# Latent/FNet phase: the middle-token term of the token transform moved from a one-row fp32 matmul to a 128-row fp32r matmul with a high part and a low part

A Trainium2 kernel in raw Bass, reviewed for correctness before it was run.

## The reference

~~~python
import jax, jax.numpy as jnp
from jax import lax
import numpy as np
D_MODEL = 1024
BATCH = 1
SEQ = 1024
DEPTH = 2
DEC_BATCH = 1
DEC_SEQ = 512
PAST_LEN = 128
GRID_W = 64
NA_HEADS = 8
NA_HEAD_DIM = 64
NA_WIN_ROWS = 8
NA_WIN_COLS = 16
NA_W = NA_HEADS * NA_HEAD_DIM
CONV_CH = 512
CONV_WIDTH = 31
MLA_HEADS = 8
MLA_NOPE = 64
MLA_ROPE = 32
MLA_V = 64
Q_LORA = 256
KV_LORA = 128
ROPE_THETA = 10000.0
ATTN_BLOCK = 128
MLA_W = MLA_HEADS * MLA_V
FNET_GROUPS = 4
FNET_GROUP_DIM = 128
FNET_W = FNET_GROUPS * FNET_GROUP_DIM
PLE_DIM = 256
EPS = 1e-6
N_EVEN = (DEPTH + 1) // 2
N_ODD = DEPTH // 2
EVEN_SPLITS = (NA_W, NA_W, NA_W, NA_W, CONV_CH, CONV_CH, CONV_CH)
ODD_SPLITS = (Q_LORA, KV_LORA, MLA_ROPE, MLA_W, FNET_W, FNET_W)
EVEN_IN = sum(EVEN_SPLITS)
ODD_IN = sum(ODD_SPLITS)
kernel_name = "hybrid_natten_conformer_mla_fnet_encoder"
def _split(z, sizes):
    idx = [int(c) for c in np.cumsum(sizes)[:-1]]
    return jnp.split(z, idx, axis=-1)
def _rmsnorm(x, g):
    xf = x.astype(jnp.float32)
    y = xf * lax.rsqrt(jnp.mean(xf * xf, axis=-1, keepdims=True) + EPS)
    return (y * g.astype(jnp.float32)).astype(x.dtype)
def _layernorm(x, g, b):
    xf = x.astype(jnp.float32)
    mu = jnp.mean(xf, axis=-1, keepdims=True)
    var = jnp.mean(jnp.square(xf - mu), axis=-1, keepdims=True)
    y = (xf - mu) * lax.rsqrt(var + EPS)
    return (y * g.astype(jnp.float32) + b.astype(jnp.float32)).astype(x.dtype)
def _rope(x, cos, sin):
    xf = x.astype(jnp.float32)
    x1, x2 = jnp.split(xf, 2, axis=-1)
    return jnp.concatenate([x1 * cos - x2 * sin, x2 * cos + x1 * sin], axis=-1).astype(x.dtype)
def _na_indices(rows):
    kh = min(NA_WIN_ROWS, rows)
    r = np.arange(rows)
    rs = np.clip(r - kh // 2, 0, rows - kh)
    key_r = rs[:, None] + np.arange(kh)[None, :]
    c = np.arange(GRID_W)
    cs = np.clip(c - NA_WIN_COLS // 2, 0, GRID_W - NA_WIN_COLS)
    key_c = cs[:, None] + np.arange(NA_WIN_COLS)[None, :]
    idx = (key_r[:, None, :, None] * GRID_W + key_c[None, :, None, :]).reshape(rows, GRID_W, kh * NA_WIN_COLS)
    dr = key_r - r[:, None] + NA_WIN_ROWS - 1
    dc = key_c - c[:, None] + NA_WIN_COLS - 1
    return (jnp.asarray(idx, jnp.int32), jnp.asarray(dr, jnp.int32), jnp.asarray(dc, jnp.int32))
def _neighbourhood_attention(q, k, v, rpb):
    b, s, h, dh = q.shape
    rows = s // GRID_W
    idx, dr, dc = _na_indices(rows)
    n_keys = idx.shape[-1]
    scale = NA_HEAD_DIM ** -0.5
    q_rows = jnp.moveaxis(q.reshape(b, rows, GRID_W, h, dh), 1, 0)
    def row(args):
        q_r, idx_r, dr_r = args
        kg = jnp.take(k, idx_r, axis=1)
        vg = jnp.take(v, idx_r, axis=1)
        bias = rpb[:, dr_r[None, :, None], dc[:, None, :]].reshape(h, GRID_W, n_keys)
        sc = jnp.einsum('bwhd,bwlhd->bhwl', q_r, kg).astype(jnp.float32) * scale + bias.astype(jnp.float32)[None]
        a = jax.nn.softmax(sc, axis=-1).astype(v.dtype)
        return jnp.einsum('bhwl,bwlhd->bwhd', a, vg)
    out = lax.map(row, (q_rows, idx, dr))
    return jnp.moveaxis(out, 0, 1).reshape(b, s, h * dh)
def _mla_attention(qn, qr, kn, kr, v):
    b, s, h, _ = qn.shape
    nb = s // ATTN_BLOCK
    scale = (MLA_NOPE + MLA_ROPE) ** -0.5
    qn_b = jnp.moveaxis(qn.reshape(b, nb, ATTN_BLOCK, h, MLA_NOPE), 1, 0)
    qr_b = jnp.moveaxis(qr.reshape(b, nb, ATTN_BLOCK, h, MLA_ROPE), 1, 0)
    def blk(args):
        qn_i, qr_i = args
        sc = (jnp.einsum('bqhd,bkhd->bhqk', qn_i, kn)
              + jnp.einsum('bqhr,bkr->bhqk', qr_i, kr)).astype(jnp.float32) * scale
        a = jax.nn.softmax(sc, axis=-1).astype(v.dtype)
        return jnp.einsum('bhqk,bkhd->bqhd', a, v)
    out = lax.map(blk, (qn_b, qr_b))
    return jnp.moveaxis(out, 0, 1).reshape(b, s, h * MLA_V)
def _even_mixer(h, w_in, rpb, dw_w, dw_b, cln_g, cln_b, w_out):
    b, s, _ = h.shape
    z = h @ w_in
    q, k, v, g_a, u_a, u_b, g_b = _split(z, EVEN_SPLITS)
    shp = (b, s, NA_HEADS, NA_HEAD_DIM)
    a_out = _neighbourhood_attention(q.reshape(shp), k.reshape(shp), v.reshape(shp), rpb)
    a_out = a_out * jax.nn.silu(g_a)
    u = u_a * jax.nn.sigmoid(u_b)
    u = lax.conv_general_dilated(u, dw_w[:, None, :], window_strides=(1,),
                                 padding=[(CONV_WIDTH // 2, CONV_WIDTH // 2)],
                                 dimension_numbers=('NWC', 'WIO', 'NWC'),
                                 feature_group_count=CONV_CH) + dw_b
    u = jax.nn.silu(_layernorm(u, cln_g, cln_b)) * jax.nn.silu(g_b)
    return jnp.concatenate([a_out, u], axis=-1) @ w_out
def _odd_mixer(h, w_in, q_norm_g, kv_norm_g, w_uq, w_ukv, w_out):
    b, s, _ = h.shape
    z = h @ w_in
    c_q, c_kv, k_rope, g_c, f_in, g_d = _split(z, ODD_SPLITS)
    pos = jnp.arange(s, dtype=jnp.float32)
    inv_freq = ROPE_THETA ** (-jnp.arange(0, MLA_ROPE, 2, dtype=jnp.float32) / MLA_ROPE)
    ang = pos[:, None] * inv_freq[None, :]
    cos, sin = jnp.cos(ang), jnp.sin(ang)
    q = (_rmsnorm(c_q, q_norm_g) @ w_uq).reshape(b, s, MLA_HEADS, MLA_NOPE + MLA_ROPE)
    qn, qr = q[..., :MLA_NOPE], q[..., MLA_NOPE:]
    qr = _rope(qr, cos[:, None, :], sin[:, None, :])
    kv = (_rmsnorm(c_kv, kv_norm_g) @ w_ukv).reshape(b, s, MLA_HEADS, MLA_NOPE + MLA_V)
    kn, vv = kv[..., :MLA_NOPE], kv[..., MLA_NOPE:]
    kr = _rope(k_rope, cos, sin)
    c_out = _mla_attention(qn, qr, kn, kr, vv) * jax.nn.silu(g_c)
    f = f_in.reshape(b, s, FNET_GROUPS, FNET_GROUP_DIM).astype(jnp.float32)
    f = jnp.fft.fft2(f, axes=(1, 3), norm='ortho').real.reshape(b, s, FNET_W).astype(h.dtype)
    d_out = f * jax.nn.silu(g_d)
    return jnp.concatenate([c_out, d_out], axis=-1) @ w_out
def _trunk(x, p, g_pre, g_post, w_ple, w_ple_gate,
           w_in_e, rpb, dw_w, dw_b, cln_g, cln_b, w_out_e,
           w_in_o, q_norm_g, kv_norm_g, w_uq, w_ukv, w_out_o):
    for i in range(DEPTH):
        h = _rmsnorm(x, g_pre[i])
        j = i // 2
        if i % 2 == 0:
            o = _even_mixer(h, w_in_e[j], rpb[j], dw_w[j], dw_b[j], cln_g[j], cln_b[j], w_out_e[j])
        else:
            o = _odd_mixer(h, w_in_o[j], q_norm_g[j], kv_norm_g[j], w_uq[j], w_ukv[j], w_out_o[j])
        x = x + _rmsnorm(o, g_post[i])
        x = x + jax.nn.sigmoid(x @ w_ple_gate[i]) * (p[i] @ w_ple[i])
    return x
def setup_inputs(seed: int = 0) -> dict:
    key = jax.random.key(seed)
    ks = jax.random.split(key, 24)
    f32 = jnp.float32
    def nrm(k, shape, fan_in):
        return jax.random.normal(k, shape, f32) * (fan_in ** -0.5)
    def gain(k, shape):
        return 1.0 + 0.02 * jax.random.normal(k, shape, f32)
    return {
        "x_prompt": jax.random.normal(ks[0], (BATCH, SEQ, D_MODEL), f32),
        "x_sample": jax.random.normal(ks[1], (DEC_BATCH, DEC_SEQ, D_MODEL), f32),
        "p_prompt": jax.random.normal(ks[2], (DEPTH, BATCH, SEQ, PLE_DIM), f32),
        "p_sample": jax.random.normal(ks[3], (DEPTH, DEC_BATCH, DEC_SEQ, PLE_DIM), f32),
        "g_pre": gain(ks[4], (DEPTH, D_MODEL)),
        "g_post": gain(ks[5], (DEPTH, D_MODEL)),
        "w_ple": nrm(ks[6], (DEPTH, PLE_DIM, D_MODEL), PLE_DIM),
        "w_ple_gate": nrm(ks[7], (DEPTH, D_MODEL, D_MODEL), D_MODEL),
        "w_in_e": nrm(ks[8], (N_EVEN, D_MODEL, EVEN_IN), D_MODEL),
        "rpb": 0.1 * jax.random.normal(ks[9], (N_EVEN, NA_HEADS, 2 * NA_WIN_ROWS - 1, 2 * NA_WIN_COLS - 1), f32),
        "dw_w": nrm(ks[10], (N_EVEN, CONV_WIDTH, CONV_CH), CONV_WIDTH),
        "dw_b": 0.02 * jax.random.normal(ks[11], (N_EVEN, CONV_CH), f32),
        "cln_g": gain(ks[12], (N_EVEN, CONV_CH)),
        "cln_b": 0.02 * jax.random.normal(ks[13], (N_EVEN, CONV_CH), f32),
        "w_out_e": nrm(ks[14], (N_EVEN, NA_W + CONV_CH, D_MODEL), NA_W + CONV_CH),
        "w_in_o": nrm(ks[15], (N_ODD, D_MODEL, ODD_IN), D_MODEL),
        "q_norm_g": gain(ks[16], (N_ODD, Q_LORA)),
        "kv_norm_g": gain(ks[17], (N_ODD, KV_LORA)),
        "w_uq": nrm(ks[18], (N_ODD, Q_LORA, MLA_HEADS * (MLA_NOPE + MLA_ROPE)), Q_LORA),
        "w_ukv": nrm(ks[19], (N_ODD, KV_LORA, MLA_HEADS * (MLA_NOPE + MLA_V)), KV_LORA),
        "w_out_o": nrm(ks[20], (N_ODD, MLA_W + FNET_W, D_MODEL), MLA_W + FNET_W),
    }
def reference(x_prompt, x_sample, p_prompt, p_sample, g_pre, g_post, w_ple, w_ple_gate,
              w_in_e, rpb, dw_w, dw_b, cln_g, cln_b, w_out_e,
              w_in_o, q_norm_g, kv_norm_g, w_uq, w_ukv, w_out_o):
    y_prompt = _trunk(x_prompt, p_prompt, g_pre, g_post, w_ple, w_ple_gate,
                      w_in_e, rpb, dw_w, dw_b, cln_g, cln_b, w_out_e,
                      w_in_o, q_norm_g, kv_norm_g, w_uq, w_ukv, w_out_o)
    y_sample = _trunk(x_sample, p_sample, g_pre, g_post, w_ple, w_ple_gate,
                      w_in_e, rpb, dw_w, dw_b, cln_g, cln_b, w_out_e,
                      w_in_o, q_norm_g, kv_norm_g, w_uq, w_ukv, w_out_o)
    return (y_prompt, y_sample)
_drawn_inputs = setup_inputs
def setup_inputs(seed=0):
    import zlib
    import numpy as np
    out = dict(_drawn_inputs(seed))
    spreads = {}
    factors = {'g_post': 2.951,
     'rpb': 3.265,
     'cln_g': 3.467,
     'cln_b': 3.714,
     'q_norm_g': 8.0,
     'kv_norm_g': 8.0}
    for name, (base, spread) in spreads.items():
        noise = np.random.default_rng([zlib.crc32(name.encode()), seed]).standard_normal(out[name].shape)
        drawn = base * np.exp(spread * noise) if base else spread * noise
        out[name] = __import__('jax').numpy.asarray(drawn.astype(out[name].dtype))
    for name, factor in factors.items():
        out[name] = (out[name] * factor).astype(out[name].dtype)
    return out
~~~

## The kernel before

This version passed the check below.

Parts that the change does not touch are left out, as marked.

~~~python
import math
from contextlib import ExitStack
import concourse.bass as bass
from concourse import mybir
import numpy as np
F32 = mybir.dt.float32
F32R = mybir.dt.float32r
ALU = mybir.AluOpType
ACT = mybir.ActivationFunctionType
AX = mybir.AxisListType
P = 128
D = 1024
SEQS = (1024, 512)
TOK = sum(SEQS)
NT = TOK // P
NB = TOK // 512
KC = D // P
HALF = 512
HEADS = 8
DH = 64
ROPE = 32
PLE = 256
GRID = 64
TAPS = 31
PAD = TAPS // 2
EPS = 1e-6
BIG = 1e30
PAIRCOLS = KC * HALF
QCOLS = PAIRCOLS // 4
PAIRS = ["u0", "u1", "q", "v", "k", "ga", "gb",
# ... lines 31 to 34 left out
WALL = [n for n in PAIRS if n[:2] != "o7"] + ["lat", "gc", "f", "gd"]
PIDX = {n: i for i, n in enumerate(PAIRS)}
QBASE = [4 * i for i in range(len(PAIRS) + 1)]
THREE = ((0, 0), (0, 1), (1, 0))
class Ctx:
# ... lines 40 to 54 left out
    def sem(self, name):
        s = self.nc.alloc_semaphore(name=name)
        self.sems.append(s)
        return s
    def dram(self):
        d = lambda name, *shape: self.nc.dram_tensor(name, list(shape), F32).ap()
# ... lines 61 to 83 left out
    def sb(self, name, shape, dt=F32):
        return self.stack.enter_context(self.nc.sbuf_tensor(name, shape, dt))
ROWS_BYTES = 2 * KC * TOK * 4
EARLY = 204064
OP_ROWS = 177856
PLE_AT = 214720
SUMS_AT = 229056
# ... lines 91 to 142 left out
UOFF = (PAD, PAD + 512, 2 * PAD + 1024)
UW = 3 * PAD + TOK
CW = PAD + TOK
PADS = ((0, UOFF[0]), (UOFF[0] + SEQS[0], UOFF[2]), (UOFF[2] + SEQS[1], UW))
# ... lines 147 to 165 left out
FM_ORDER = [(c, b) for c in range(4) for b in range(NB)]
U_ORDER = [(2 * cc + s, b) for cc in range(2) for b in range(NB) for s in range(2)]
U_FIRST = [(c, 0) for c in range(4)] + [(2 * cc + s, b) for cc in range(2) for b in (1, 2) for s in range(2)]
def in_even(g, na, os):
# ... lines 170 to 190 left out
    GROUPS = [(k, b) for b in range(NB) for k in range(KC)]
    GROUP_AT = {(0, k): [KC // 2 + k] for k in range(KC // 2)}
# ... lines 193 to 199 left out
    ps = st.enter_context(nc.psum_tensor("ie_ps", [P, 6, HALF], F32))
    ps_n = st.enter_context(nc.psum_tensor("ie_ps_n", [P, 2, HALF], F32))
# ... lines 202 to 215 left out
    U = len(kinds)
# ... lines 217 to 228 left out
    SUM_LOADS = [18, 30, 33, 42, 45, 54]
    CONV_IN, CONV_LAG = [8, 12, 18, 24], 2
# ... lines 231 to 248 left out
    SCALE = {"q": DH ** -0.5, "v": 0.5, "k": 1.0}
# ... lines 250 to 568 left out
NG = NT // 2
class Pipeline:
    CREDITS = {"scored": 0, "minned": 2, "exped": 0, "turned": 3, "hi": 0, "lo": 2, "weighed": NG + 1,
# ... lines 572 to 583 left out
J = 2 * NT
DRAIN = 10
# ... lines 586 to 615 left out
COLTYPE = (0, 1, 1, 2)
NA_T = 12
NA_U = 6
NA_TILE = [(2, cb) for cb in range(4)] + [(b, cb) for cb in range(4) for b in range(2)]
NA_QPOS = [4 * b + cb for b, cb in NA_TILE]
NA_KEYS = [3 if b < 2 else 2 for b, cb in NA_TILE]
# ... lines 622 to 668 left out
def natten(g, even, rows, os):
    nc = g.nc
    with ExitStack() as st:
# ... lines 672 to 675 left out
        T = [even.T, sb("table", [P, 2, 3, 384])[:]]
# ... lines 677 to 679 left out
        K = [even.K, sb("k", [P, TOK], F32R)[:]]
        vraw = sb("v_raw", [P, 24, P])
        V = sb("v", [P, 2, 24, P], F32R)
        S = sb("s", [P, 3, 384])
        PT = [sb("pt_hi", [P, 2, 6, P], F32R), sb("pt_lo", [P, 2, 6, P], F32R)]
# ... lines 685 to 688 left out
        ps_s = st.enter_context(nc.psum_tensor("na_ps_s", [P, 2, HALF], F32))
        ps_t = st.enter_context(nc.psum_tensor("na_ps_t", [P, 2, 2, HALF], F32))
        ps_pv = st.enter_context(nc.psum_tensor("na_ps_pv", [P, HALF], F32))
        ps_back = st.enter_context(nc.psum_tensor("na_ps_back", [P, HALF], F32))
        sem = lambda n: g.sem("na_" + n)
        qk_in, xt_in = [even.qk_in, sem("qk_in1")], [even.xt_in, sem("xt_in1")]
        QK_IN = 16 * 3
# ... lines 696 to 701 left out
        NTILES, NPAIRS = HEADS * NA_T, HEADS * NA_U
# ... lines 703 to 789 left out
        def _(pe):
            def scores(j):
# ... lines 792 to 802 left out
                pe.matmul(dst, Q1[s][:, q:q + P], keys, start=True, stop=False)
                pe.matmul(dst, Q2[s][:, q:q + P], keys, start=False, stop=True).then_inc(scored, 1)
            def turn(j):
                u, a = j // 2, j % 2
# ... lines 807 to 860 left out
        def _(act):
# ... lines 862 to 866 left out
            def high(u):
# ... lines 868 to 870 left out
                n = chunks(u) * P
                act.copy(PT[0][:, u % 2, 0:2 * chunks(u)].rearrange("p (a c) k -> p a (c k)", a=2), ps_t[:, u % 2, :, 0:n]).then_inc(hi, 1)
            def copy(u):
                act.wait_ge(weighed, u + 1)
                if u >= 2:
                    act.wait_ge(back, u - 1)
                act.copy(pv_sb[:, u % 2], ps_pv[:, 0:256]).then_inc(copied, 1)
            for u in range(NPAIRS + 3):
                for a in range(2):
# ... lines 880 to 886 left out
        def _(dve):
            def minimum(j):
# ... lines 889 to 897 left out
                dve.tensor_tensor_reduce(S[:, j % 3, 0:P * n], ps_s[:, j % 2, 0:P * n], tab, -1.0, 3e38, ALU.add, ALU.min,
                                         mins[:, j % 3:j % 3 + 1]).then_inc(minned, 1)
            def low(u):
                dve.wait_ge(hi, u + 1)
                n = chunks(u) * P
# ... lines 903 to 933 left out
class OutRows:
# ... lines 935 to 969 left out
    def first_high(self, act):
        act.wait_ge(self.side_in[0], 32)
        for a in range(2):
            act.copy(self.g.XT[0][:, 2 * a:2 * a + 2, 0:HALF], self.block(a)).then_inc(self.hi, 2)
    def first_low(self, dve):
        for a in range(2):
# ... lines 976 to 978 left out
class Ple:
# ... lines 980 to 1002 left out
    def split_weights(self, pool, c):
        hi, lo = self.w[c]
        pool.wait_ge(self.w_in, 16 * (c + 1))
        pool.tensor_tensor(hi[:], self.w_raw[:], self.g.zero[:, 0:1].broadcast_to([P, 2 * HALF]), ALU.add).then_inc(self.w_split, 1)
        pool.wait_ge(self.w_split, 2 * c + 1)
        pool.tensor_tensor(lo[:], self.w_raw[:], hi[:].bitcast(F32), ALU.subtract).then_inc(self.w_split, 1)
    def split_rows(self, pool, u):
        hi, lo = [x[:, u % 2] for x in self.p]
        pool.wait_ge(self.p_in[u % 2], 16 * (u // 2 + 1))
        if u >= 2:
            pool.wait_ge(self.mm, u - 1)
        pool.tensor_tensor(hi, self.p_raw[:, u % 2], self.g.zero[:, 0:1].broadcast_to([P, PLE]), ALU.add).then_inc(self.p_split, 1)
        pool.wait_ge(self.p_split, 2 * u + 1)
        pool.tensor_tensor(lo, self.p_raw[:, u % 2], hi.bitcast(F32), ALU.subtract).then_inc(self.p_split, 1)
LEAD = 3
SPLITS = [("side", t) for t in range(LEAD + 1)] + [("main", 0)] + [
    x for t in range(NT) for x in (("main", t + 1), ("side", t + LEAD + 1)) if x[1] < NT]
def out_proj(g, l, rows, ple):
# ... lines 1021 to 1023 left out
    with ExitStack() as st:
# ... lines 1025 to 1032 left out
        ps = st.enter_context(nc.psum_tensor(pre + "ps", [P, 8, HALF], F32))
# ... lines 1034 to 1048 left out
        TURNS = 2 * NT if l == 0 else NT
# ... lines 1050 to 1053 left out
        def _(sp):
# ... lines 1055 to 1070 left out
            for i in range(NT + lag):
# ... lines 1072 to 1075 left out
                if i == 3:
                    sp.dma_start(gpost[:], g.g_post[l:l + 1, :].broadcast_to([P, D])).then_inc(gpost_in, 16)
                if i == 6:
                    ple.load_weights(sp, 0)
# ... lines 1080 to 1136 left out
        def _(act):
            def half_hi(kind, t):
# ... lines 1139 to 1142 left out
                else:
                    act.wait_ge(turned, turn(kind, t))
                    src = half_at(kind, t)
                act.copy(g.XT[0][:, k0:k0 + 4, t * P:(t + 1) * P], src.rearrange("p (k c) -> p k c", c=P)).then_inc(hi, 1)
            def split_hi(t):
                act.wait_ge(turned, TURNS + t + 1)
                act.copy(g.XT[0][:, :, t * P:(t + 1) * P], full_at(t).rearrange("p (k c) -> p k c", c=P)).then_inc(hi, 1)
            def evict(t):
                src = product_at(t)
                act.wait_ge(mm_done, t + 1)
                if t >= 2:
                    act.wait_ge(stored[t % 2], 16 * (t // 2))
                act.copy(ost[:, t % 2], src).then_inc(staged, 1)
                act.wait_ge(staged, t + 1)
                act.activation(src, src, ACT.Square, accum_out=ss[:, 0, t:t + 1]).then_inc(squared, 1)
# ... lines 1158 to 1266 left out
def gate(g, l, ple, od, os, spent):
# ... lines 1268 to 1270 left out
    with ExitStack() as st:
# ... lines 1272 to 1280 left out
        ps_p = st.enter_context(nc.psum_tensor(pre + "ps_p", [P, 2, HALF], F32))
        ps = st.enter_context(nc.psum_tensor(pre + "ps", [P, 2, HALF], F32))
        ps_t = st.enter_context(nc.psum_tensor(pre + "ps_t", [P, 2, D], F32))
# ... lines 1284 to 1288 left out
        U = 2 * NT
# ... lines 1290 to 1292 left out
        def copy_h(act, t):
            act.wait_ge(turned, t + 1)
            act.copy(od.rows[:, :, t * P:(t + 1) * P], ps_t[:, t % 2].rearrange("p (k c) -> p k c", c=P)).then_inc(copied, 1)
        def turn_h(pe, v):
            pe.wait_ge(h_rows, 2 * (v + 1))
# ... lines 1298 to 1302 left out
        def _(sp):
# ... lines 1304 to 1306 left out
            if l == 0:
                sp.dma_start(gpre[:], g.g_pre_row.broadcast_to([P, D])).then_inc(gpre_in, 16)
            def load(u):
                c, t, s = u // NT, u % NT, u % 3
# ... lines 1311 to 1378 left out
        def _(act):
            for done in g.x1_out:
                act.wait_ge(*done)
            for u in range(U + 3):
                if u < U:
# ... lines 1384 to 1386 left out
                    elif u >= 2:
                        act.wait_ge(x2_rows, 2 * (u - 2) + 1)
                    act.activation(th[:, u % 2], ps[:, u % 2], ACT.Tanh, scale=0.5).then_inc(tanhed, 1)
                if l == 0 and 1 <= u <= U:
                    v = u - 1
# ... lines 1392 to 1463 left out
NQ, NKV = 256, 128
R0 = NQ + NKV
LATS = R0 + DH + ROPE
ODD_ROWS = ("A11", "A12", "S2", "S3", "S1", "S4", "A22")
ODD_BLOCKS = ("B11", "B21", "T2", "T3", "T1", "B22", "T4")
ODD_PAIRS = (("lat", "gc"), ("f", "gd"))
ODD_SUMS = ("T2", "T1", "T4", "T3")
HT = NT // 2
HTOK = HT * P
ODD_G1 = 7 * HT
ODD_G2 = 7 * 8
ODD_UNITS = ODD_G1 + ODD_G2
ODD_ENTRIES = 2 * ODD_G1
FIRST_ENTRIES = 3
# ... lines 1478 to 1482 left out
class OddRows:
    def __init__(self, g):
# ... lines 1485 to 1496 left out
        sem = lambda n: g.nc.alloc_semaphore(name="io_" + n)
# ... lines 1498 to 1501 left out
    def block(self, name, j):
        if name in self.S:
            return self.S[name][:, :, j * P:(j + 1) * P]
        return self.tile(*{"A11": (0, 0), "A12": (0, 1), "A21": (1, 0), "S1": (1, 0), "A22": (1, 1)}[name], j)
# ... lines 1506 to 1516 left out
    def high(self, act, e):
        if self.slot_used(e):
            act.wait_ge(self.mm, self.slot_used(e))
        act.copy(self.part(0, e), self.source(e)).then_inc(self.hi, 1)
    def low(self, dve, e):
        dve.wait_ge(self.hi, e + 1)
        dve.tensor_tensor(self.part(1, e), self.source(e), self.part(0, e).bitcast(F32), ALU.subtract).then_inc(self.lo, 1)
# ... lines 1524 to 1531 left out
class OddSums:
    SLICES, EARLY = 8, 6
    def __init__(self, g):
        self.g = g
        self.raw_in, self.summed, self.stored = [g.nc.alloc_semaphore(name="os_" + n) for n in ("raw_in", "summed", "stored")]
# ... lines 1537 to 1564 left out
def in_odd(g, od):
# ... lines 1566 to 1571 left out
    ps = st.enter_context(nc.psum_tensor("io_ps", [P, 6, HALF], F32))
    ps_t = st.enter_context(nc.psum_tensor("io_ps_t", [P, 2, HALF], F32))
# ... lines 1574 to 1582 left out
    LAT = 5
# ... lines 1584 to 1595 left out
    OUTS = {1: "C11", 4: "C22", 5: "C12", 6: "C21"}
# ... lines 1597 to 1624 left out
    FIRST_AT = {3: 1, 4: 1, 5: 2, 6: 2, 7: 3, 8: 3}
# ... lines 1626 to 1633 left out
    TURN_AT = {ODD_G1 + 8 * 3 + x: t for t, x in enumerate((0, 1, 2, 3, 5, 7))}
# ... lines 1635 to 1700 left out
    def _(pool):
        def low(N):
            q, used = highs_at[N]
            if used:
# ... lines 1705 to 1728 left out
    def _(act):
# ... lines 1730 to 1737 left out
        def tanh(o):
            i, x = gate_number(o), at_stage(o)
            if i >= 2:
                act.wait_ge(gated, i - 1)
            act.activation(th[:, i % 2, 0:x.shape[-1]], x, ACT.Tanh, scale=0.5).then_inc(tanhed, 1)
        def high(t):
            act.wait_ge(turned, t + 1)
            act.wait_ge(od.lo, ODD_G1 + (1 if t < HT else 5) * HT)
            for k in range(3):
                act.activation(la.L[0][:, k, t * P:(t + 1) * P], ps_t[:, t % 2, k * P:(k + 1) * P], ACT.Copy,
                               scale=latg[:, k:k + 1]).then_inc(hi, 1)
        def wait_entry(e):
            if e < ODD_G1:
# ... lines 1751 to 1755 left out
        for N in range(ODD_UNITS + 1):
# ... lines 1757 to 1789 left out
            if unit(N)[1] == 0:
                act.wait_ge(mm_done, N + 1)
                act.copy(od.u[:, unit(N)[3]], product(N)).then_inc(copied, 1)
            if N < 3:
                entries()
    @g.cur.vector
    def _(dve):
# ... lines 1797 to 1833 left out
        def latent(o):
# ... lines 1835 to 1846 left out
            dve.tensor_tensor(x[:, R0 + DH:LATS], tmp[:, 0], tmp[:, 1], ALU.add).then_inc(latent_ops, 1)
        def low(t):
            at = lambda part, k: la.L[part][:, k, t * P:(t + 1) * P]
            dve.wait_ge(hi, 3 * (t + 1))
# ... lines 1851 to 1885 left out
    def _(pe):
# ... lines 1887 to 1906 left out
        for N in range(ODD_UNITS):
            group, i, x, cols = unit(N)
            B = 7 * group + i
# ... lines 1910 to 1933 left out
class Operands:
    LOADS, PREPS = 48, 6
# ... lines 1936 to 1953 left out
    def prep(self, g, pool, h, s):
        zeros = g.zero[:, 0:1].broadcast_to([P, TOK])
        pool.wait_ge(self.loaded, h * self.LOADS + self.LOADS)
        pool.tensor_tensor(self.Q[0][:, s], self.xq[:], zeros, ALU.add).then_inc(self.prepped, 1)
        pool.tensor_tensor(self.K[0][:, s], self.xk[:], zeros, ALU.add).then_inc(self.prepped, 1)
        pool.tensor_tensor(self.V[:, s, :, 0:DH], self.xv[:], g.zero3, ALU.add).then_inc(self.prepped, 1)
        pool.wait_ge(self.prepped, h * self.PREPS + 3)
# ... lines 1961 to 1963 left out
def latent_fnet(g, la, ml):
    nc = g.nc
    st = ExitStack()
    at = g.region(ml.end).sb
    NS = 5
    stage = [at(f"la_stage{i}", [P, TOK]) for i in range(NS)]
    qscale = g.region(g.base + 52224).sb("la_qscale", [P, TOK])
    at = g.region(g.base + 114048).sb
    f, EO = at("fn_f", [P, 2, TOK]), at("fn_eo", [P, 4, 2, TOK // 2])
    end = g.base + 150912
    yh = g.region(end).sb("fn_y_half", [1, 2, P])
    dft_ch = g.region(end + 1536).sb("fn_dft_ch", [P, 2 * P])
    at = g.region(end + 2560).sb
    falt, fsum, mid = at("fn_falt", [P, 4, 2]), at("fn_alternating", [P, 4, 2, 2]), at("fn_mid", [P, 4, 2])
    at = g.region(ml.end + 12288).sb
    gd, a_sb = at("fn_gate", [P, 2, TOK]), at("fn_a", [P, 2, HALF])
    alt = g.region(g.base + 114048).sb("fn_alt", [1, HALF])
    halves = lambda ap: ap.rearrange("p (r e k) -> p r e k", e=2, k=P)
    Y = [[halves(ml.Q[i][:, 1]) for i in range(2)], [halves(ml.K[1 - i][:, 1]) for i in range(2)]]
    S = g.region(ml.end - 4 * TOK).sb("fn_s", [P, TOK])
    ps_y = st.enter_context(nc.psum_tensor("fn_ps_y", [P, 2, HALF], F32))
    ps_yh = st.enter_context(nc.psum_tensor("fn_ps_yh", [P, HALF], F32))
    ps_half = st.enter_context(nc.psum_tensor("fn_ps_half", [P, HALF], F32))
    ps = st.enter_context(nc.psum_tensor("la_ps", [P, 4, HALF], F32))
    ps_a, ps_b = ps[:, 0:2], ps[:, 2:4]
    L = la.L
    sem = lambda n: g.sem("la_" + n)
    scale_in, mm_done, by_act, by_dve, stored = sem("scale_in"), sem("mm"), sem("by_act"), sem("by_dve"), [sem(f"stored{i}") for i in range(NS)]
    sem = lambda n: g.sem("fn_" + n)
    consts_in, alt_in, f_in, gd_in = sem("consts_in"), sem("alt_in"), [sem("f_in0"), sem("f_in1")], [sem("gd_in0"), sem("gd_in1")]
    odd_zero, folded, y_mm, y_hi, y_lo, yh_done = sem("odd_zero"), sem("folded"), sem("y_mm"), sem("y_hi"), sem("y_lo"), sem("yh_done")
    a_mm, b_mm, half_mm, a_copied, half_copied, unfolded = (
        sem("a_mm"), sem("b_mm"), sem("half_mm"), sem("a_copied"), sem("half_copied"), sem("unfolded"))
    mixed, out = sem("mixed"), [sem("out0"), sem("out1")]
    NGR, NB_TILES = 4, NT // NB
    FOLDS, ROUNDS = 9, NT // 4
    SEQ = [(0, SEQS[0]), (SEQS[0], SEQS[1])]
    g.fnet_half = (half_copied, 2 * NGR)
    g.fnet_mm = (b_mm, 2 * NGR)
    g.fnet_out = [(s, 32 * NGR // 2) for s in out]
    groups = [x for i in range(4) for x in (("k", i), ("q", 2 * i), ("q", 2 * i + 1), ("v", i))]
    groups[1:4] = [("v", 0), ("q", 0), ("q", 1)]
    NG_UP = len(groups)
    n_act = [3 * sum(x[0] != "q" for x in groups[:i]) for i in range(NG_UP + 1)]
    n_dve = [3 * sum(x[0] == "q" for x in groups[:i]) for i in range(NG_UP + 1)]
    FIRST = 13
# ... lines 2010 to 2015 left out
    def _(sp):
        def load(c):
            if c >= 2:
                sp.wait_ge(folded, FOLDS * (c - 1))
            sp.dma_start(f[:, c % 2], g.f[c]).then_inc(f_in[c % 2], 16)
        def load_gate(c):
# ... lines 2022 to 2027 left out
        load(0)
        sp.dma_start(dft_ch[:], g.c_dft_ch).then_inc(consts_in, 16)
        load(1)
        for n in quarters("dft")[:2]:
            load_quarter(g, sp, n)
        for i, (kind, n) in enumerate(groups):
# ... lines 2034 to 2040 left out
            else:
                dst = g.qs[n]
            sp.dma_start(dst, src).then_inc(stored[i % NS], 16)
            if i in (4, 8):
                load(i // 4 + 1)
            if i in (2, 3):
                load_quarter(g, sp, quarters("dft")[i])
            if i == 12:
                sp.wait_ge(folded, 3 * FOLDS)
                sp.dma_start(alt[:], g.c_alt).then_inc(alt_in, 16)
        sp.wait_ge(mm_done, 3 * NG_UP)
        for i in range(NS):
            sp.wait_ge(stored[i], 16 * len(range(i, NG_UP, NS)))
        load_gate(0)
        load_gate(1)
        ml.load_rope(g, sp)
        ml.load(g, sp, 0, slice(0, DH))
        for c in range(NGR):
            for i, (t0, n) in enumerate(SEQ):
                sp.wait_ge(mixed, 2 * c + i + 1)
                sp.dma_start(g.dmix[c, :, t0:t0 + n], gd[:, c % 2, t0:t0 + n]).then_inc(out[c % 2], 16)
            if c + 2 < NGR:
                load_gate(c + 2)
# ... lines 2064 to 2073 left out
    def _(dve):
        def fold(c):
            x = f[:, c % 2]
            dve.wait_ge(f_in[c % 2], 16 * (c // 2 + 1))
            if c == 0:
                dve.memset(EO[:, :, 1, 0:513:512], 0.0).then_inc(odd_zero, 1)
            dve.tensor_copy(EO[:, c, 0, 0:513:512], x[:, 0:1025:1024]).then_inc(folded, 1)
            dve.tensor_copy(mid[:, c], x[:, 512:1281:768]).then_inc(folded, 1)
            for t0, n in SEQ:
                for i, op in enumerate((ALU.add, ALU.subtract)):
                    dve.tensor_tensor(EO[:, c, i, t0 // 2 + 1:t0 // 2 + n // 2], x[:, t0 + 1:t0 + n // 2],
                                      x[:, t0 + n - 1:t0 + n // 2:-1], op).then_inc(folded, 1)
            for i, (t0, n) in enumerate(SEQ):
                dve.tensor_reduce(fsum[:, c, i], x[:, t0:t0 + n].rearrange("p (s two) -> p two s", two=2), AX.X, ALU.add).then_inc(folded, 1)
            dve.wait_ge(folded, FOLDS * c + FOLDS - 1)
            dve.tensor_tensor(falt[:, c], fsum[:, c, :, 0], fsum[:, c, :, 1], ALU.subtract).then_inc(folded, 1)
        def low(c, r):
            i = ROUNDS * c + r
            part = lambda x: Y[x][c % 2][:, 2 * r:2 * r + 2]
            dve.wait_ge(y_hi, i + 1)
            dve.tensor_tensor(part(1), ps_y[:, i % 2].rearrange("p (c e k) -> p c e k", c=2, e=2), part(0).bitcast(F32),
                              ALU.subtract).then_inc(y_lo, 1)
        def unfold(c, i):
            t0, n = SEQ[i]
            w, m = 2 * c + i, n // 2
            dve.wait_ge(a_copied, w + 1)
            dve.wait_ge(b_mm, w + 1)
            if i == 0 and c:
                dve.wait_ge(mixed, 2 * c)
            dve.tensor_tensor(S[:, t0:t0 + m], a_sb[:, w % 2, 0:m], ps_b[:, w % 2, 0:m], ALU.add).then_inc(unfolded, 1)
            dve.tensor_tensor(S[:, t0 + m + 1:t0 + n], a_sb[:, w % 2, m - 1:0:-1], ps_b[:, w % 2, m - 1:0:-1],
                              ALU.subtract).then_inc(unfolded, 1)
        def mix(c, i):
# ... lines 2107 to 2109 left out
            dve.wait_ge(half_copied, 2 * c + i + 1)
            dve.tensor_tensor(gd[:, c % 2, t0:t0 + n], S[:, t0:t0 + n], gd[:, c % 2, t0:t0 + n], ALU.mult).then_inc(mixed, 1)
        dve.wait_ge(g.cleared, 1)
        dve.wait_ge(scale_in, 16)
# ... lines 2114 to 2120 left out
                if i >= NS:
                    dve.wait_ge(stored[i % NS], 16 * (i // NS))
                for j in range(3):
                    u = 3 * i + j
                    cols = slice(j * 512, (j + 1) * 512)
                    dve.wait_ge(mm_done, u + 1)
                    dve.tensor_tensor(stage[i % NS][:, cols], ps[:, u % 4], qscale[:, cols], ALU.mult).then_inc(by_dve, 1)
            if i in (3, 6, 10, 14):
                fold(i // 4)
        for c in range(NGR):
            for r in range(ROUNDS):
                if r == 2 and c:
                    mix(c - 1, 0)
                    mix(c - 1, 1)
                if c + 1 < NGR:
                    low(c + 1, r)
            for i in range(2):
                unfold(c, i)
        mix(NGR - 1, 0)
        mix(NGR - 1, 1)
    @g.cur.scalar
    def _(act):
        def high(c, r):
            i = ROUNDS * c + r
            act.wait_ge(y_mm, i + c + 1)
            if r == 0 and c >= 2:
                act.wait_ge(b_mm, 2 * (c - 1))
            act.copy(Y[0][c % 2][:, 2 * r:2 * r + 2], ps_y[:, i % 2].rearrange("p (c e k) -> p c e k", c=2, e=2)).then_inc(y_hi, 1)
        def half_rows(c):
            act.wait_ge(y_mm, (ROUNDS + 1) * (c + 1))
            if c:
                act.wait_ge(a_mm, 2 * c)
            for i, (t0, n) in enumerate(SEQ):
                act.activation(yh[:, i], ps_yh[0:1, i * P:(i + 1) * P], ACT.Copy, scale=0.5 * (n * P) ** -0.5).then_inc(yh_done, 1)
        def middle(c, i):
            t0, n = SEQ[i]
            w, m = 2 * c + i, n // 2
            if w == 0:
                act.wait_ge(stored[NS - 1], 16 * len(range(NS - 1, NG_UP, NS)))
            act.wait_ge(a_mm, w + 1)
            if w >= 2:
                act.wait_ge(unfolded, 2 * (w - 1))
            act.copy(a_sb[:, w % 2, 0:m], ps_a[:, w % 2, 0:m]).then_inc(a_copied, 1)
            act.wait_ge(half_mm, c + 1)
            if i == 0 and c:
                act.wait_ge(mixed, 2 * c)
            act.activation(S[:, t0 + m:t0 + m + 1], ps_half[:, i:i + 1], ACT.Copy, scale=0.5 * (n * P) ** -0.5).then_inc(half_copied, 1)
        act.wait_ge(g.cleared, 1)
        act.wait_ge(*g.in_odd_mm)
        for i, (kind, n) in enumerate(groups):
# ... lines 2171 to 2175 left out
            if kind != "q":
                if i >= NS:
                    act.wait_ge(stored[i % NS], 16 * (i // NS))
                for j in range(3):
                    u = 3 * i + j
                    act.wait_ge(mm_done, u + 1)
                    act.activation(stage[i % NS][:, j * 512:(j + 1) * 512], ps[:, u % 4], ACT.Copy,
                                   scale=0.5 if kind == "v" else 1.0).then_inc(by_act, 1)
            for x in {4: (0, 1), 7: (2,), 8: (3,)}.get(i, ()):
                high_quarter(g, act, quarters("dft")[x])
        half_rows(0)
        for c in range(NGR):
            if c + 1 < NGR:
                for r in range(ROUNDS):
                    if r == 2:
                        middle(c, 0)
                    high(c + 1, r)
                middle(c, 1)
                half_rows(c + 1)
            else:
                middle(c, 0)
                middle(c, 1)
    @g.cur.tensor
    def _(pe):
        def channels(c, r):
            if r == 0:
                pe.wait_ge(folded, FOLDS * (c + 1))
            i = ROUNDS * c + r
            if i >= 2:
                pe.wait_ge(y_lo, i - 1)
            for j in range(2):
                for e in range(2):
                    mm = pe.matmul(ps_y[:, i % 2, (2 * j + e) * P:(2 * j + e + 1) * P],
                                   EO[:, c, e, (2 * r + j) * P:(2 * r + j + 1) * P], dft_ch[:, e * P:(e + 1) * P],
                                   start=True, stop=True)
            mm.then_inc(y_mm, 1)
        def half_channels(c):
            if c:
                pe.wait_ge(yh_done, 2 * c)
            for i in range(2):
                mm = pe.matmul(ps_yh[0:1, i * P:(i + 1) * P], mid[:, c, i:i + 1], dft_ch[:, 0:P], start=True, stop=True)
            mm.then_inc(y_mm, 1)
        def tokens(c, i, e):
            t0, n = SEQ[i]
            w, m = 2 * c + i, n // 2
            nk = m // P
            if i == 0:
                table = lambda part, k: w_at(g, "dft", part, (e * nk + k) * m, m)
            else:
                table = lambda part, k: w_at(g, "up", part, 3072 + (e * nk + k) * m, m)
            k0 = t0 // 2 // P
            dst, done = ((ps_a, a_mm), (ps_b, b_mm))[e]
            if w >= 2:
                if e == 0:
                    pe.wait_ge(a_copied, w - 1)
                else:
                    pe.wait_ge(unfolded, 2 * (w - 1))
            else:
                evacuated(pe, 3 * NG_UP - 4 + 2 * e + w)
            if e == 0:
                pe.matmul(dst[:, w % 2, 0:m], yh[:, i], alt[:, 0:m], start=True, stop=False)
            for k in range(nk):
                for a, b in THREE:
                    mm = pe.matmul(dst[:, w % 2, 0:m], Y[a][c % 2][:, k0 + k, e], table(b, k),
                                   start=e == 1 and k + a + b == 0, stop=k == nk - 1 and a == 1)
            mm.then_inc(done, 1)
        pe.wait_ge(g.cleared, 1)
        wait_pair(g, pe, "up")
        for i, (kind, n) in enumerate(groups):
            if i == FIRST:
                pe.wait_ge(*g.in_odd_taken)
                pe.wait_ge(odd_zero, 1)
                pe.wait_ge(consts_in, 16)
                channels(0, 0)
# ... lines 2250 to 2267 left out
                    elif kind == "k":
                        terms.append((w_at(g, "up", a, 2048 + n * P, P), L[m][:, 2, cols]))
                    else:
                        terms += [(w_at(g, "up", a, k * 1024 + n * P, P), L[m][:, k, cols]) for k in range(2)]
                for x, (lhs, rhs) in enumerate(terms):
                    mm = pe.matmul(ps[:, u % 4], lhs, rhs, start=x == 0, stop=x == len(terms) - 1)
                mm.then_inc(mm_done, 1)
        half_channels(0)
        wait_pair(g, pe, "dft")
        pe.wait_ge(alt_in, 16)
        for c in range(NGR):
            more = c + 1 < NGR
            if more:
                channels(c + 1, 0)
                channels(c + 1, 1)
            pe.wait_ge(y_lo, ROUNDS * (c + 1))
            pe.wait_ge(yh_done, 2 * (c + 1))
            if c:
                pe.wait_ge(half_copied, 2 * c)
            pe.matmul(ps_half[:, 0:2], dft_ch[:, 0:P], falt[:, c], start=True, stop=True).then_inc(half_mm, 1)
            tokens(c, 0, 0)
            if more:
                channels(c + 1, 2)
            tokens(c, 1, 0)
            tokens(c, 0, 1)
            if more:
# ... lines 2294 to 2296 left out
KEYS = [(0, 8) if t < 8 else (8, 4) for t in range(NT)]
ML_BATCHES = [KEYS[t][1] // 4 for t in range(NT)]
def mla(g, ml, bl, wb):
    nc = g.nc
    with ExitStack() as st:
        region = g.region(ml.end)
        sb = lambda name, shape, dt=F32: region.sb("mla_" + name, shape, dt)
        S = sb("s", [P, 2, 2 * HALF])
        PT = [sb("pt_hi", [P, 2, 8, 256], F32R), sb("pt_lo", [P, 2, 8, 256], F32R)]
# ... lines 2306 to 2309 left out
        ps_s = st.enter_context(nc.psum_tensor("mla_ps_s", [P, 2, 2 * HALF], F32))
        ps_t = st.enter_context(nc.psum_tensor("mla_ps_t", [P, 2, HALF], F32))
        ps_pv = st.enter_context(nc.psum_tensor("mla_ps_pv", [P, HALF], F32))
        ps_back = st.enter_context(nc.psum_tensor("mla_ps_back", [P, HALF], F32))
        fold, fold_in = sb("fold", [P, DH]), g.sem("mla_fold_in")
        pl = Pipeline(g, "mla", minned=0, exped=2)
        CHUNKS = {2: range(5), 3: range(5, 10), 4: range(10, 14), 6: range(14, 21), 7: range(21, 28)}
        STEPS = (-3, -2, -1, 0, 3, 4, 5)
        LAST_STEPS = (-3, -2, -1, 0, 1, 2, 3)
        W_HIGH = {NT * h + (LAST_STEPS if h == HEADS - 1 else STEPS)[i]: p for h, c in CHUNKS.items() for i, p in enumerate(c)}
# ... lines 2320 to 2413 left out
        def _(act):
# ... lines 2415 to 2431 left out
            LAST = HEADS * NT
# ... lines 2433 to 2475 left out
OUT_BLOCKS = ("B11", "T3", "B21", "T2", "T1", "B22", "T4")
GATE_BLOCKS = ("B11", "B21", "T4", "T2", "T3", "T1", "B22")
OUT_ROWS = ("A11", "S3", "A12", "S2", "S1", "S4", "A22")
GATE_ROWS = ("A11", "A12", "A22", "S2", "S3", "S1", "S4")
NU = 7 * HT
RING, AHEAD = 6, 5
X1_STEP = [32, 33, 34, 36, 37, 38, 42, 43, 44, 46, 47, 48]
class Blocks:
# ... lines 2484 to 2535 left out
    def high(self, act, N):
        self.wait_source(act, N)
        if N >= RING:
            act.wait_ge(self.mm, N - RING + 1)
        act.copy(self.part(0, N), self.source(N)).then_inc(self.hi, 1)
    def low(self, dve, N):
        dve.wait_ge(self.hi, N + 1)
        dve.tensor_tensor(self.part(1, N), self.source(N), self.part(0, N).bitcast(F32), ALU.subtract).then_inc(self.lo, 1)
# ... lines 2544 to 2561 left out
class WeightBlocks:
    AREA = {"B11": 6, "B21": 7, "T2": 2, "T3": 1, "T1": 5, "B22": 4, "T4": 3, "B12": 5}
    PIECES = 2 * 7
# ... lines 2565 to 2598 left out
    def high(self, act, p):
        m, b, q, name = self.piece(p)
        act.wait_ge(self.summed, 8 * (m + 1))
        if p >= 4:
            act.wait_ge(self.hi_stored[p % 4], 16 * (p // 4))
            act.wait_ge(self.lo, p - 3)
        act.copy(self.stage(p), self.area(name, q)).then_inc(self.hi, 1)
    def low(self, pool, p):
        m, b, q, name = self.piece(p)
        pool.wait_ge(self.hi, p + 1)
        pool.tensor_tensor(self.area(name, q, True), self.area(name, q), self.stage(p).bitcast(F32), ALU.subtract).then_inc(self.lo, 1)
    def store(self, sp, p):
        m, b, q, name = self.piece(p)
# ... lines 2612 to 2614 left out
        sp.wait_ge(self.lo, p + 1)
        sp.dma_start(self.g.blocks[m, b, 1, :, cols], self.area(name, q, True).bitcast(F32)).then_inc(self.lo_stored, 16)
    def wait_stored(self, sp):
        for s in self.hi_stored:
# ... lines 2619 to 2629 left out
def out_and_gate(g, bl, wb):
    nc = g.nc
    l = 1
    N_ALL = 2 * NU
    with ExitStack() as st:
        ps_e = st.enter_context(nc.psum_tensor("og_ps_e", [P, 2, HALF], F32))
        ps = st.enter_context(nc.psum_tensor("og_ps", [P, 4, HALF], F32))
        ps_t = st.enter_context(nc.psum_tensor("og_ps_t", [P, 2, HALF], F32))
# ... lines 2638 to 2648 left out
        OUTPUT = {1: (0, 0), 4: (1, 0), 5: (1, 1), 6: (0, 1)}
# ... lines 2650 to 2656 left out
        E = len(UNITS)
        SQUARE = {12: (0, 0), 24: (1, 1), 30: (0, 1), 36: (1, 0)}
# ... lines 2659 to 2666 left out
        def _(sp):
# ... lines 2668 to 2698 left out
            for N in range(N_ALL):
                if 2 <= N - 3 < NT:
                    load_gate(N - 3)
                if N == 17:
                    sp.wait_ge(mixed, NT)
                    sp.dma_start(bl.gpost[:], g.g_post[l:l + 1, :].broadcast_to([P, D])).then_inc(gpost_in, 16)
                if N == 20:
                    load_weights(0)
# ... lines 2707 to 2772 left out
        def _(act):
            def main_copy(t):
                act.wait_ge(main_turned, t + 1)
                act.copy(bl.raw[:, :, 1, t * P:(t + 1) * P], wide(ps_t[:, t % 2])).then_inc(bl.main_copied, 1)
            def copy_rows(t):
                act.wait_ge(turned, t + 1)
# ... lines 2779 to 2786 left out
            def tanh(e):
                act.wait_ge(totalled, e + 1)
                if e >= 2:
                    act.wait_ge(x2_rows, 2 * (e - 2) + 1)
                act.activation(bl.th[:, e % 2], bl.G[:, e % 2], ACT.Tanh, scale=0.5).then_inc(tanhed, 1)
            def embedding_high(e):
                act.wait_ge(p_in[e % 2], 16 * (e // 2 + 1))
                if e >= 2:
                    act.wait_ge(e_mm, e - 1)
                act.copy(bl.p[0][:, e % 2], bl.p_raw[:, e % 2]).then_inc(p_hi, 1)
            for N in range(N_ALL + 1):
                if N - 3 in x1_at:
# ... lines 2799 to 2806 left out
                if N < HT or NU <= N < NU + HT or NU + 2 * HT <= N < NU + 3 * HT:
# ... lines 2808 to 2810 left out
                    dst = bl.u[:, N] if N < HT else bl.o11[:, N - NU] if N < NU + HT else saved(N - NU - 2 * HT)
                    act.copy(dst, ps[:, N % 4]).then_inc(u_copied, 1)
                if N in squares:
                    square(N)
# ... lines 2815 to 2986 left out
def build(nc, io, phases=99):
    with ExitStack() as stack:
# ... lines 2989 to 3008 left out
        ring_sem = lambda name: nc.alloc_semaphore(name=name)
# ... lines 3010 to 3037 left out
def lay_out(inputs):
# ... lines 3039 to 3063 left out
            by[f"out{l}_{h}"] = pair(w_out[:, c * HALF:(c + 1) * HALF])
            by[f"gate{l}_{h}"] = pair(f["w_ple_gate"][l][:, c * HALF:(c + 1) * HALF])
    def dft(n, fn):
        a = np.arange(n // 2)
        return (fn(2 * np.pi * (np.outer(a, a) % n) / n) * 0.5 / np.sqrt(n * P)).astype(np.float32)
    by["up"] = pair(uq, un, uv, dft(512, np.cos), dft(512, np.sin))
    by["dft"] = pair(dft(1024, np.cos), dft(1024, np.sin))
    a = np.outer(np.arange(P), np.arange(P)) % P * (2 * np.pi / P)
    dft_ch = np.concatenate([np.cos(a), -np.sin(a)], 1).astype(np.float32)
    alt = (1.0 - 2.0 * (np.arange(HALF) % 2))[None]
    pos = np.concatenate([np.arange(s, dtype=np.float32) for s in SEQS])
    inv = (np.float32(10000.0) ** (-np.arange(0, ROPE, 2, dtype=np.float32) / np.float32(ROPE))).astype(np.float32)
    ang = pos[:, None] * inv[None, :]
    cos, sin = np.cos(ang).astype(np.float32), np.sin(ang).astype(np.float32)
    rope_k = np.concatenate([cos, cos, -sin, sin], 1).reshape(NT, P, 2 * ROPE).transpose(1, 0, 2)
    c = np.float32((DH + ROPE) ** -0.5)
    qscale = np.full((P, TOK), -c, np.float32)
    qscale[DH:] = -c * np.concatenate([cos, cos, -sin, sin], 1).T
    qc, qr = np.arange(P) // 8, np.arange(P) % 8
# ... lines 3083 to 3114 left out
def kernel(**inputs):
# ... lines 3116 to 3119 left out
    io = {n: nc.dram_tensor(n, a.shape, F32, kind="ExternalInput").ap() for n, a in arrays.items()}
    io["y"] = nc.dram_tensor("y", (TOK, D), F32, kind="ExternalOutput").ap()
# ... lines 3122 to 3125 left out
~~~

## The change

The middle-token row times the alternating vector was a K=1 fp32 matmul opening each `e == 0` accumulation group of `tokens`. The change makes it one fp32r matmul, like the rest of the group. `half_channels` replicates the row over all partitions with a broadcast stationary operand, ScalarE writes the rounded high part, and VectorE replaces row 32 by the remainder. The alternating table is nonzero only in rows 0 and 32, so a single pass adds high and low parts and keeps near-fp32 accuracy.

~~~diff
--- before.py
+++ after.py
@@ -1970,15 +1970,16 @@
     qscale = g.region(g.base + 52224).sb("la_qscale", [P, TOK])
     at = g.region(g.base + 114048).sb
     f, EO = at("fn_f", [P, 2, TOK]), at("fn_eo", [P, 4, 2, TOK // 2])
     end = g.base + 150912
-    yh = g.region(end).sb("fn_y_half", [1, 2, P])
+    yh = g.region(end).sb("fn_y_half", [P, 2, P], F32R)
     dft_ch = g.region(end + 1536).sb("fn_dft_ch", [P, 2 * P])
     at = g.region(end + 2560).sb
     falt, fsum, mid = at("fn_falt", [P, 4, 2]), at("fn_alternating", [P, 4, 2, 2]), at("fn_mid", [P, 4, 2])
     at = g.region(ml.end + 12288).sb
     gd, a_sb = at("fn_gate", [P, 2, TOK]), at("fn_a", [P, 2, HALF])
-    alt = g.region(g.base + 114048).sb("fn_alt", [1, HALF])
+    alt_raw = g.region(g.base + 114048).sb("fn_alt_raw", [P, HALF])
+    alt = g.region(g.base + 114048 + 2048).sb("fn_alt", [P, HALF], F32R)
     halves = lambda ap: ap.rearrange("p (r e k) -> p r e k", e=2, k=P)
     Y = [[halves(ml.Q[i][:, 1]) for i in range(2)], [halves(ml.K[1 - i][:, 1]) for i in range(2)]]
     S = g.region(ml.end - 4 * TOK).sb("fn_s", [P, TOK])
     ps_y = st.enter_context(nc.psum_tensor("fn_ps_y", [P, 2, HALF], F32))
@@ -1990,14 +1991,16 @@
     sem = lambda n: g.sem("la_" + n)
     scale_in, mm_done, by_act, by_dve, stored = sem("scale_in"), sem("mm"), sem("by_act"), sem("by_dve"), [sem(f"stored{i}") for i in range(NS)]
     sem = lambda n: g.sem("fn_" + n)
     consts_in, alt_in, f_in, gd_in = sem("consts_in"), sem("alt_in"), [sem("f_in0"), sem("f_in1")], [sem("gd_in0"), sem("gd_in1")]
-    odd_zero, folded, y_mm, y_hi, y_lo, yh_done = sem("odd_zero"), sem("folded"), sem("y_mm"), sem("y_hi"), sem("y_lo"), sem("yh_done")
+    odd_zero, folded, y_mm, y_hi, y_lo = sem("odd_zero"), sem("folded"), sem("y_mm"), sem("y_hi"), sem("y_lo")
+    yh_hi, yh_lo, alt_ready = sem("yh_hi"), sem("yh_lo"), sem("alt_ready")
     a_mm, b_mm, half_mm, a_copied, half_copied, unfolded = (
         sem("a_mm"), sem("b_mm"), sem("half_mm"), sem("a_copied"), sem("half_copied"), sem("unfolded"))
     mixed, out = sem("mixed"), [sem("out0"), sem("out1")]
     NGR, NB_TILES = 4, NT // NB
     FOLDS, ROUNDS = 9, NT // 4
+    LOW_ROW = 32
     SEQ = [(0, SEQS[0]), (SEQS[0], SEQS[1])]
     g.fnet_half = (half_copied, 2 * NGR)
     g.fnet_mm = (b_mm, 2 * NGR)
     g.fnet_out = [(s, 32 * NGR // 2) for s in out]
@@ -2046,9 +2049,9 @@
             if i in (2, 3):
                 load_quarter(g, sp, quarters("dft")[i])
             if i == 12:
                 sp.wait_ge(folded, 3 * FOLDS)
-                sp.dma_start(alt[:], g.c_alt).then_inc(alt_in, 16)
+                sp.dma_start(alt_raw[:], g.c_alt).then_inc(alt_in, 16)
         sp.wait_ge(mm_done, 3 * NG_UP)
         for i in range(NS):
             sp.wait_ge(stored[i], 16 * len(range(i, NG_UP, NS)))
         load_gate(0)
@@ -2092,8 +2095,14 @@
             part = lambda x: Y[x][c % 2][:, 2 * r:2 * r + 2]
             dve.wait_ge(y_hi, i + 1)
             dve.tensor_tensor(part(1), ps_y[:, i % 2].rearrange("p (c e k) -> p c e k", c=2, e=2), part(0).bitcast(F32),
                               ALU.subtract).then_inc(y_lo, 1)
+        def half_rows_low(c):
+            low = slice(LOW_ROW, LOW_ROW + 1)
+            dve.wait_ge(yh_hi, 2 * (c + 1))
+            for i, (t0, n) in enumerate(SEQ):
+                dve.scalar_tensor_tensor(yh[low, i], ps_yh[low, i * P:(i + 1) * P], 0.5 * (n * P) ** -0.5, yh[low, i].bitcast(F32),
+                                         ALU.mult, ALU.subtract).then_inc(yh_lo, 1)
         def unfold(c, i):
             t0, n = SEQ[i]
             w, m = 2 * c + i, n // 2
             dve.wait_ge(a_copied, w + 1)
@@ -2126,17 +2135,20 @@
                     dve.wait_ge(mm_done, u + 1)
                     dve.tensor_tensor(stage[i % NS][:, cols], ps[:, u % 4], qscale[:, cols], ALU.mult).then_inc(by_dve, 1)
             if i in (3, 6, 10, 14):
                 fold(i // 4)
+        half_rows_low(0)
         for c in range(NGR):
             for r in range(ROUNDS):
                 if r == 2 and c:
                     mix(c - 1, 0)
                     mix(c - 1, 1)
                 if c + 1 < NGR:
                     low(c + 1, r)
-            for i in range(2):
-                unfold(c, i)
+            unfold(c, 0)
+            if c + 1 < NGR:
+                half_rows_low(c + 1)
+            unfold(c, 1)
         mix(NGR - 1, 0)
         mix(NGR - 1, 1)
     @g.cur.scalar
     def _(act):
@@ -2150,9 +2162,9 @@
             act.wait_ge(y_mm, (ROUNDS + 1) * (c + 1))
             if c:
                 act.wait_ge(a_mm, 2 * c)
             for i, (t0, n) in enumerate(SEQ):
-                act.activation(yh[:, i], ps_yh[0:1, i * P:(i + 1) * P], ACT.Copy, scale=0.5 * (n * P) ** -0.5).then_inc(yh_done, 1)
+                act.activation(yh[:, i], ps_yh[:, i * P:(i + 1) * P], ACT.Copy, scale=0.5 * (n * P) ** -0.5).then_inc(yh_hi, 1)
         def middle(c, i):
             t0, n = SEQ[i]
             w, m = 2 * c + i, n // 2
             if w == 0:
@@ -2183,8 +2195,10 @@
                                    scale=0.5 if kind == "v" else 1.0).then_inc(by_act, 1)
             for x in {4: (0, 1), 7: (2,), 8: (3,)}.get(i, ()):
                 high_quarter(g, act, quarters("dft")[x])
         half_rows(0)
+        act.wait_ge(alt_in, 16)
+        act.copy(alt[:], alt_raw[:]).then_inc(alt_ready, 1)
         for c in range(NGR):
             if c + 1 < NGR:
                 for r in range(ROUNDS):
                     if r == 2:
@@ -2210,11 +2224,11 @@
                                    start=True, stop=True)
             mm.then_inc(y_mm, 1)
         def half_channels(c):
             if c:
-                pe.wait_ge(yh_done, 2 * c)
+                pe.wait_ge(yh_lo, 2 * c)
             for i in range(2):
-                mm = pe.matmul(ps_yh[0:1, i * P:(i + 1) * P], mid[:, c, i:i + 1], dft_ch[:, 0:P], start=True, stop=True)
+                mm = pe.matmul(ps_yh[:, i * P:(i + 1) * P], mid[:, c, i:i + 1].broadcast_to([P, P]), dft_ch[:, 0:P], start=True, stop=True)
             mm.then_inc(y_mm, 1)
         def tokens(c, i, e):
             t0, n = SEQ[i]
             w, m = 2 * c + i, n // 2
@@ -2232,8 +2246,10 @@
                     pe.wait_ge(unfolded, 2 * (w - 1))
             else:
                 evacuated(pe, 3 * NG_UP - 4 + 2 * e + w)
             if e == 0:
+                if w == 0:
+                    pe.wait_ge(alt_ready, 1)
                 pe.matmul(dst[:, w % 2, 0:m], yh[:, i], alt[:, 0:m], start=True, stop=False)
             for k in range(nk):
                 for a, b in THREE:
                     mm = pe.matmul(dst[:, w % 2, 0:m], Y[a][c % 2][:, k0 + k, e], table(b, k),
@@ -2273,16 +2289,15 @@
                     mm = pe.matmul(ps[:, u % 4], lhs, rhs, start=x == 0, stop=x == len(terms) - 1)
                 mm.then_inc(mm_done, 1)
         half_channels(0)
         wait_pair(g, pe, "dft")
-        pe.wait_ge(alt_in, 16)
         for c in range(NGR):
             more = c + 1 < NGR
             if more:
                 channels(c + 1, 0)
                 channels(c + 1, 1)
             pe.wait_ge(y_lo, ROUNDS * (c + 1))
-            pe.wait_ge(yh_done, 2 * (c + 1))
+            pe.wait_ge(yh_lo, 2 * (c + 1))
             if c:
                 pe.wait_ge(half_copied, 2 * c)
             pe.matmul(ps_half[:, 0:2], dft_ch[:, 0:P], falt[:, c], start=True, stop=True).then_inc(half_mm, 1)
             tokens(c, 0, 0)
@@ -3069,9 +3084,10 @@
     by["up"] = pair(uq, un, uv, dft(512, np.cos), dft(512, np.sin))
     by["dft"] = pair(dft(1024, np.cos), dft(1024, np.sin))
     a = np.outer(np.arange(P), np.arange(P)) % P * (2 * np.pi / P)
     dft_ch = np.concatenate([np.cos(a), -np.sin(a)], 1).astype(np.float32)
-    alt = (1.0 - 2.0 * (np.arange(HALF) % 2))[None]
+    alt = np.zeros((P, HALF))
+    alt[0] = alt[32] = 1.0 - 2.0 * (np.arange(HALF) % 2)
     pos = np.concatenate([np.arange(s, dtype=np.float32) for s in SEQS])
     inv = (np.float32(10000.0) ** (-np.arange(0, ROPE, 2, dtype=np.float32) / np.float32(ROPE))).astype(np.float32)
     ang = pos[:, None] * inv[None, :]
     cos, sin = np.cos(ang).astype(np.float32), np.sin(ang).astype(np.float32)
~~~

## The check

The check is the build for the chip, then a run in the instruction-level simulator with its race detector on. The run must end, and the outputs must be finite and agree with the reference within bounds. The ways it can end:

A. it passes
B. a data race: two accesses to the same memory (SBUF, PSUM or DRAM) that nothing orders, a PSUM bank conflict among them
C. a semaphore race: a wait that different increments can meet, or an increment or clear that is not ordered with a wait and can change what the wait sees
D. deadlock or hang: instructions wait on each other for ever, whether the build finds the cycle, the simulator stops, or the run times out
E. NaN or inf turns up in an output or on the way
F. wrong values: finite, but they differ from the reference by more than the check allows
G. a read of memory that was never written or still holds another tile's data, or an access out of bounds
H. the build refuses the kernel: no space, an operand or instruction that the hardware rules do not allow, or a check of the builder such as low-precision accumulation
I. the chip stops the program with an error

## The review, before the run

**Algebra.** `mid[:, c, i:i+1].broadcast_to([P, P])` makes every row of `ps_yh` the same product. ScalarE writes `yh[:, i]` = round(scale·x) on all 128 rows. VectorE then writes row 32 as scale·x − hi. `alt` is ±1 in rows 0 and 32 and zero elsewhere, so the matmul gives (hi + lo)·alt. The other rows hold finite hi values times 0. ±1 survives rounding exactly. Both engines use the same scale, `0.5 * (n * P) ** -0.5`.

**Addresses.**
- `yh` takes 2·128·4 = 1024 bytes at `end`, and `dft_ch` starts at `end + 1536`.
- `alt_raw` and `alt` take bytes 0–2048 and 2048–4096 of `f[:, 0]`, which is 6144 bytes long.
- Slot 0 of `f` is last filled by `load(2)` and last read by `fold(2)`. SP waits `folded, 3 * FOLDS` (27) before the DMA, and ScalarE waits `alt_in`. The ScalarE write to the second 2 KiB is therefore ordered behind those reads too. `load(3)` uses slot 1.

**`yh` ordering.** ScalarE's rewrite waits `a_mm, 2 * c`. Those matmuls run after PE's `yh_lo` wait of 2c, so they also follow VectorE's in-place write. VectorE waits `yh_hi, 2 * (c + 1)`. PE waits `yh_lo, 2 * (c + 1)` before `tokens`. Each sum has one producer engine and two increments per c, 8 in all.

**`ps_yh` ordering.** PE's next write waits `yh_lo, 2 * c`, which implies both ScalarE reads and both VectorE reads are finished. ScalarE and VectorE never read the bank together, because VectorE needs both `yh_hi` increments first. PSUM use is still 2+1+1+4 = 8 banks. The two matmuls use disjoint columns, each with start and stop, so clearing the written bits costs nothing. All rows that are read have been written.

**Deadlock.** The new edge is VectorE waiting on `half_rows(c + 1)` between its two unfolds.
- `half_rows(c + 1)` needs `half_channels(c + 1)` on PE and `middle(c, 1)` on ScalarE.
- `middle(c, 1)` needs `unfolded` ≥ 4c. `tokens(c, 1, 1)` needs the same 4c, if `half_channels` comes after it in the omitted lines. All 4c come from earlier values of c.
- At c=1 that is 4, already reached by `unfold(0, 0)` and `unfold(0, 1)`. Nothing on the path needs `unfold(c, 1)`.
- `channels(c + 1, 2)` needs `y_lo` ≥ 3c + 4, met by `low(c + 1, 0)` earlier on VectorE.
- `half_rows_low(0)` follows all group evictions, so PE can finish the groups and `half_channels(0)`.
- ScalarE's `alt_in` wait depends only on SP and `fold(2)`, both earlier.

**Uninitialised reads.** `yh`, `alt_raw` and `alt` are now written on all 128 partitions, and the host table is (P, HALF).

**Operand rules.** The VectorE operands all start at partition 32. One input is in PSUM and one in SBUF, so the Trainium skill's rule in "VectorE: DVE Perf Modes" about two SBUF inputs in different quadrants does not apply. Both operands of the new fp32r matmul come from engine instructions with an F32R output; that is why `alt_raw` is copied rather than loaded straight into `alt`. The in-place subtraction reads and writes the same elements in order. The local name `low` shadows the function only inside `half_rows_low`.

**Next phase.** The second 2 KiB of the old `f` slot is now live until the last `a_mm`. `mla` reuses space from `ml.end`. VectorE cannot overwrite it early, because `unfold(3, 1)` waits `b_mm` ≥ 8. Other writers are in omitted code, but any full-partition buffer over the neighbouring `alt` bytes already needed such a wait. PE's final `yh_lo` ≥ 8 covers the reuse of the `ps_yh` bank.

**Least trusted.** The least trusted place is the zero-step stationary operand in `half_channels`, with the positional argument order of `scalar_tensor_tensor` next. The Trainium skill's "TensorE: Matmul & The Clock Gate" puts a column-step range on fast weight load that includes zero, and fp32 does not use that path. The two extra semaphores net against the semaphore limit cannot be counted from the visible lines.

Chances: A 0.86, B 0.04, C 0.01, D 0.02, E 0.01, F 0.02, G 0.01, H 0.03, I 0.00.

Forecast: A

## The result

The version passed the check. It also gave the right result on a Trainium2 chip.

## Why

The change holds because the new high and low parts of `yh` form a strict chain, and the alternating table picks out exactly the two rows that matter.

**Numbers.** `mid[:, c, i:i + 1].broadcast_to([P, P])` gives 128 equal rows in `ps_yh`. ScalarE stores the rounded high part in every row. VectorE then replaces row 32 with the scaled product minus that high part, reading the old value through `yh[low, i].bitcast(F32)`. The host sets `alt[0] = alt[32]` to the alternating signs and leaves the other rows zero, so one matmul adds high and low. The remaining rows are finite and meet zeros. If row 32 had kept the high part, the term would have counted about twice. If the table had not been zeroed elsewhere, extra copies would have entered the sum. Neither was run.

**Order on `yh`.**
- ScalarE gives two `yh_hi` per c, and VectorE waits `dve.wait_ge(yh_hi, 2 * (c + 1))` before it touches row 32.
- PE waits `pe.wait_ge(yh_lo, 2 * (c + 1))` before `tokens`.
- ScalarE's next write waits `act.wait_ge(a_mm, 2 * c)`, which counts the matmuls that read the old rows.

Leaving PE on the high count would have let it read row 32 while VectorE rewrote it (not run).

**Order on `ps_yh`.** Two engines now read the bank. PE's next write waits `pe.wait_ge(yh_lo, 2 * c)`, and VectorE is the last reader, so this covers both. The `yh_hi` wait also keeps ScalarE's and VectorE's reads of the bank apart.

**The table.** `alt_raw` and `alt` take bytes 0–4096 of `f[:, 0]`, which is 6144 bytes long. SP waits `folded, 3 * FOLDS` = 27, so `fold(2)`, the last reader of that slot, is done. ScalarE's copy follows `alt_in`, and PE's first use waits `pe.wait_ge(alt_ready, 1)`. The removed PE wait on `alt_in` is implied by this one.

**No cycle.** On VectorE the order, apart from the `mix` calls, is `low(c + 1, r)` for r = 0, 1, 2, then `unfold(c, 0)`, `half_rows_low(c + 1)`, `unfold(c, 1)`. On ScalarE, `half_rows(c + 1)` follows `middle(c, 1)`, which for c ≥ 1 waits `unfolded` ≥ 4c; at c = 1 that is 4, all from c = 0. So nothing in the printed code before `half_rows(c + 1)` needs the `unfold(c, 1)` that stands behind the new wait.

Placing `half_rows_low(c + 1)` ahead of the loop over r would have deadlocked (not run). At c = 0, `low(1, 0)` would then stand behind it on VectorE. VectorE would wait for `half_rows(1)`, which on ScalarE follows `high(1, 2)`. That needs `channels(1, 2)` on PE, which waits `y_lo` ≥ 4, and `low(1, 0)` supplies the fourth increment.

**Not settled.** The place of `half_channels(c + 1)` on PE is in omitted lines. So are any earlier and later users, apart from `f`, of the bytes that `yh` and `alt` now hold on all partitions; the pass reports no conflict there but does not show which waits prevent it. The runs do not show how close the values come to the bounds, or whether the high part alone would pass. Nothing shows whether the change is faster.

## On a chip

A simulator pass alone leaves open whether silicon treats the zero-step stationary operand and the in-place fp32r subtraction in the same way. Two engines meeting in a PSUM bank, which the Trainium skill's page "PSUM — Partial Sum Buffer" says raises an error and can corrupt data, is among the races that the check looks for. Here the reported chip run gave the right result. For `ps_yh`, the code's `y_mm`, `yh_hi` and `yh_lo` waits keep the engines apart.

## The review in hindsight

The forecast was right. The deciding step was the walk along the new VectorE wait, ending "Nothing on the path needs `unfold(c, 1)`", together with the observation that PE's `yh_lo` wait covers both readers of `ps_yh`.

One step was weaker than it reads. On reuse of the new bytes by the next phase, the review says "any full-partition buffer over the neighbouring `alt` bytes already needed such a wait". The old `fn_alt` covered only 2048 bytes, so a buffer lying solely on the second 2 KiB needed no such wait before. That was an argument from likelihood.

The review also checked that `yh` ends before `dft_ch`, but did not ask who used those bytes earlier on partitions 1 to 127, which the old one-row `yh` never touched. The line `act.wait_ge(*g.in_odd_mm)` ahead of ScalarE's first write bears on this, though its full cover depends on omitted code. The pass shows no conflict in either place.

## What to carry to other kernels

When a second engine starts to read or rewrite a buffer that had one consumer, move every reuse wait to the last engine in the chain, and check that the wait implies that all earlier readers have finished. When a blocking step is inserted into an engine's stream, list what its supplier needs, directly and through other engines, and confirm that none of it stands behind the new wait on the same engine. When a buffer grows from one partition to all, or by more bytes, check its old and new neighbours in time as well as in address.
